# A change to a kernel

A Trainium2 kernel in raw Bass. Each change is traced through the code before it is run; then its result is given, and at the end why.

## The inputs

From the reference program:

~~~python
D_MODEL = 1024
BATCH = 1
SEQ = 512
DEPTH = 2
D_MIX = D_MODEL
D_LRU = D_MIX // 2
H_LRU = 8
LRU_BLK = D_LRU // H_LRU
CONV_W = 4
LRU_C = 8.0
D_NSA = D_MIX - D_LRU
HEAD_DIM = 64
N_HEADS = D_NSA // HEAD_DIM
N_KV = 2
GROUP = N_HEADS // N_KV
KV_W = N_KV * HEAD_DIM
CMP_LEN = 32
CMP_STRIDE = 16
CMP_HID = 256
SLC_BLK = 64
SLC_TOPK = 16
WINDOW = 512
WIN_QBLK = 128
SLC_QBLK = 64
ROPE_THETA = 10000.0
EPS = 1e-6
NEG = -1e30
FORCE_BONUS = 1e4
SCALE = HEAD_DIM ** -0.5
D_IN = 2 * D_LRU + 2 * D_NSA + 6 * KV_W + 3 * N_HEADS
kernel_name = 'hymba_griffin_nsa_hybrid'
F32 = jnp.float32
_drawn_inputs = setup_inputs
def setup_inputs(seed: int = 0) -> dict:
    key = jax.random.key(seed)
    ks = jax.random.split(key, 20)
    nrm = lambda k, shape, scale: jax.random.normal(k, shape, dtype=F32) * scale
    u = jax.random.uniform(ks[7], (DEPTH, D_LRU), dtype=F32, minval=0.9, maxval=0.999)
    a0 = u ** (1.0 / LRU_C)
    return {
        'x': nrm(ks[0], (BATCH, SEQ, D_MODEL), 1.0),
        'norm_g': 1.0 + nrm(ks[1], (DEPTH, D_MODEL), 0.02),
        'w_in': nrm(ks[2], (DEPTH, D_MODEL, D_IN), D_MODEL ** -0.5),
        'conv_w': nrm(ks[3], (DEPTH, CONV_W, D_LRU), CONV_W ** -0.5),
        'conv_b': nrm(ks[4], (DEPTH, D_LRU), 0.02),
        'lru_wa': nrm(ks[5], (DEPTH, H_LRU, LRU_BLK, LRU_BLK), LRU_BLK ** -0.5),
        'lru_ba': nrm(ks[6], (DEPTH, D_LRU), 0.02),
        'lru_wi': nrm(ks[8], (DEPTH, H_LRU, LRU_BLK, LRU_BLK), LRU_BLK ** -0.5),
        'lru_bi': nrm(ks[9], (DEPTH, D_LRU), 0.02),
        'lru_lambda': jnp.log(a0) - jnp.log1p(-a0),
        'cmp_pos_k': nrm(ks[10], (DEPTH, CMP_LEN, HEAD_DIM), 0.1),
        'cmp_pos_v': nrm(ks[11], (DEPTH, CMP_LEN, HEAD_DIM), 0.1),
        'cmp_k_w1': nrm(ks[12], (DEPTH, CMP_LEN * HEAD_DIM, CMP_HID), (CMP_LEN * HEAD_DIM) ** -0.5),
        'cmp_k_w2': nrm(ks[13], (DEPTH, CMP_HID, HEAD_DIM), CMP_HID ** -0.5),
        'cmp_v_w1': nrm(ks[14], (DEPTH, CMP_LEN * HEAD_DIM, CMP_HID), (CMP_LEN * HEAD_DIM) ** -0.5),
        'cmp_v_w2': nrm(ks[15], (DEPTH, CMP_HID, HEAD_DIM), CMP_HID ** -0.5),
        'w_out': nrm(ks[16], (DEPTH, D_MIX, D_MODEL), D_MIX ** -0.5),
        'final_g': 1.0 + nrm(ks[17], (D_MODEL,), 0.02),
    }
def setup_inputs(seed=0):
    import zlib
    import numpy as np
    out = dict(_drawn_inputs(seed))
    spreads = {}
    factors = {'norm_g': 4.944,
     'lru_ba': 8.0,
     'lru_bi': 8.0,
     'cmp_pos_k': 8.0,
     'cmp_pos_v': 3.366,
     'final_g': 2.875}
    for name, (base, spread) in spreads.items():
        noise = np.random.default_rng([zlib.crc32(name.encode()), seed]).standard_normal(out[name].shape)
        drawn = base * np.exp(spread * noise) if base else spread * noise
        out[name] = __import__('jax').numpy.asarray(drawn.astype(out[name].dtype))
    for name, factor in factors.items():
        out[name] = (out[name] * factor).astype(out[name].dtype)
    return out
~~~

## The kernel

This version passes the check below. Parts that the changes do not touch are left out, as marked.

~~~python
from contextlib import ExitStack
import numpy as np
import concourse.bass as bass
from concourse import mybir
F32, F32R, BF16 = mybir.dt.float32, mybir.dt.float32r, mybir.dt.bfloat16
ALU, ACT, AX = mybir.AluOpType, mybir.ActivationFunctionType, mybir.AxisListType
P = 128
D_MODEL, SEQ, DEPTH = 1024, 512, 2
D_LRU = D_NSA = 512
LRU_BLK, CONV_W = 64, 4
HD, N_KV, GROUP = 64, 2, 4
CMP_LEN, CMP_STRIDE, CMP_HID = 32, 16, 256
EPS, BIG = 1e-6, 1e30
KT = D_MODEL // P
TT = SEQ // P
CT = D_LRU // P
NC = SEQ // CMP_STRIDE - CMP_LEN // CMP_STRIDE + 1
NPAIR = CMP_LEN // 2
NBLK = N_KV * NC
NCOL = NBLK + 2
HT = CMP_HID // P
COL_U, COL_GL, COL_Q, COL_GN = 0, 512, 1024, 1536
COL_KC, COL_VC, COL_KS, COL_VS, COL_KW, COL_VW, COL_GATE = 2048, 2176, 2304, 2432, 2560, 2688, 2816
N_GATE, GATE_COLS = 24, 32
PG, PFG, PCW, PCB, PBA, PBI, PLAM, NPAR = 0, 16, 24, 56, 64, 72, 80, 88
N_STAGE, N_RING, N_PT, N_E, N_SWP = 4, 3, 3, 6, 2
N_PAIR_COL = 2 * P
FIRST_PIECES = (5, 6)
ROUND_PIECES = ((3,) * 4 + (2,) * 14 + (1,) * 6, (4,) * 4 + (3,) * 12 + (2,) * 8)
SECOND_PIECES, ROUND_AHEAD, TILE_GAP = 2, 2, 12
X_AHEAD, X_ON_ACT, N_WARM = 3, (3, 5, 7), 20
FIRST, SECOND, LAST = "kc", "vc", "vw"
GROUPS = [(0, 0), (0, 1), (0, 2), (1, 2), (1, 0), (1, 1), (2, 0), (2, 2), (2, 1), (3, 2), (3, 0), (3, 1)]
def group_order(i):
    return [group for group in GROUPS if group[0] == i]
def group_end(key):
    if key[0] == "C":
        return (key[1], 2) if key[2] == 1 else None
    return key[1:3] if key[3:] == (1, key[1]) else None
def probs_before(i, b, pair):
    if i == 0:
        return []
    if i == 1 or (i, b) == (2, 0):
        return [(i - 1, 0, pair), (i - 1, 1, pair)]
    return [(i, 0, pair)] if b else [(i - 1, 1, pair)]
def score_steps():
    steps = []
    for i in range(TT):
        heads = [(pair, r) for pair in range(2) for r in range(2)]
        if i < 2:
            n = 2 - i
            steps += [(i, (0, 1), tuple(heads[at:at + n])) for at in range(0, 4, n)]
        else:
            steps += [(i, (b,), (head,)) for b in range(2) for head in heads]
    return steps
def parts(step):
    return [(b, *head) for head in step[2] for b in step[1]]
def exp_parts(step, n):
    if len(step[1]) == 1:
        return [(0, n)]
    return [(at, g) for at, part in enumerate(parts(step)) if part[0] == n for g in range(N_KV)]
def tile_rounds():
    rounds = []
    for i, b in GROUPS:
        if b == 2:
            rounds.append([("C", i, pair) for pair in range(2)])
        elif i == 0:
            rounds += [] if b else [[("P", i, 0, pair, 0), ("P", i, 1, pair, 0)] for pair in range(2)]
        elif i == 1:
            rounds += [] if b else [[("P", i, c, pair, k) for k in range(2)] for pair in range(2) for c in range(2)]
        else:
            tiles = [("P", i, b, pair, k) for pair in range(2) for k in range(i + 1)]
            rounds += [tiles[at:at + 2] for at in range(0, len(tiles), 2)]
    return rounds
def attention(l):
    rounds = tile_rounds()
    pieces = [("F", ("Z", l, f"gn{r}"), p) for r in range(4) for p in range(KT)]
    pieces += [("F", ("OL", l, j), p) for j in range(KT // 2) for p in range(KT)]
    if l == DEPTH - 1:
        pieces += [("G", l, t, c, p) for t in range(TT - 1) for c in range(2) for p in range(CT)]
# ... lines 81 to 97 left out
        def put(st):
            nonlocal silus
            out.append(st)
            if st[0] == "SG":
                silus += 1
        def finish(n, i):
            due.setdefault(n, []).append(("Y", l, i))
            due.setdefault(n + 2, []).append(("YH", l, "n", i))
            due.setdefault(n + 5, []).append(("YL", l, "n", i))
# ... lines 107 to 144 left out
    turned = {key[1:4]: n for n, tiles in enumerate(rounds) for key in tiles if key[0] == "P"}
    def score(n):
        if not ahead:
            return []
        if any(turned[unit] > n for b, pair, _ in parts(ahead[0]) for unit in probs_before(ahead[0][0], b, pair)):
            return []
        return [ahead.pop(0)]
    def exps(step):
        return [("EX", l, step, n) for n in range(2)]
# ... lines 154 to 158 left out
    for n, tiles in enumerate(rounds):
# ... lines 160 to 167 left out
        due_coefs += [key[1:3] for key in tiles if key[0] == "P" and key[3:] == (1 if key[1] else 0, 0)]
# ... lines 169 to 179 left out
        def z(name, early=()):
            if early:
                s.extend([("ZP", l, name, 0, KT // 2), *((st[0], l, *st[1:]) for st in early), ("ZP", l, name, KT // 2, KT)])
            else:
                s.append(("ZP", l, name, 0, KT))
            s.extend([("Z", l, name), ("HI", l)])
        def c1(kv, *parts):
            s.extend(("C1", l, kv, part) for part in parts)
        def add(*steps):
            s.extend((st[0], l, *st[1:]) for st in steps)
# ... lines 190 to 247 left out
        first = score_steps()[0]
# ... lines 249 to 260 left out
def stem(name):
    return name.rstrip("0123")
def ends_chunk(st):
    return st[0] in ("Z", "ON") or (st[0] == "F" and st[2] == KT - 1)
def chunk_of(st):
    return st[1] if st[0] == "F" else st
class Plan:
# ... lines 268 to 270 left out
        for key, who in (("norm", "dve"), ("params", "dve"), ("pos", "dve"), (("rb", -1), "act")):
# ... lines 272 to 309 left out
        for at, st in enumerate(sched):
# ... lines 311 to 329 left out
        for key in self.steps:
# ... lines 331 to 339 left out
        self.turn_no = {key: n for n, key in enumerate(self.turns)}
        self.data = [key for key in self.turns if key[1] != "B"]
        self.data_no = {key: n for n, key in enumerate(self.data)}
        self.groups = [st[1:] for st in sched if st[0] == "O"]
        self.group_no = {key: n for n, key in enumerate(self.groups)}
# ... lines 345 to 348 left out
        for n, key in enumerate(self.loads):
# ... lines 350 to 352 left out
    def pieces(key):
        if key[0] in ("ON", "OT"):
            return 2
        return 2 if key[0] == "Z" and stem(key[2]) in ("q", "gn") else 1
    @staticmethod
    def z_keys(key):
        return [key] if key[0] == "Z" else [(key[0], key[1], 2 * key[2] + mm) for mm in range(2)]
    @staticmethod
    def use(uses, key, who, banks):
        def last(bank):
            return max((n for n, u in enumerate(uses) if u[2] == bank), default=-1)
        bank = min(range(banks), key=last)
        uses.append((key, who, bank, last(bank)))
    def freed(self, uses, n):
        who = uses[n][1]
        return who, sum(u[1] == who for u in uses[:n + 1])
def hybrid_trunk(nc, x, norm_g, w_in, conv_w, conv_b, lru_wa, lru_ba, lru_wi, lru_bi, lru_lambda,
# ... lines 370 to 374 left out
    rope_no, step_no, turn_no, data_no, group_no = plan.rope_no, plan.step_no, plan.turn_no, plan.data_no, plan.group_no
    ctx = ExitStack()
    with ctx:
        def sb(name, shape, dt=F32):
            return ctx.enter_context(nc.sbuf_tensor(name, shape, dt))
        def sem(name):
            return ctx.enter_context(nc.semaphore(name))
        def psum(name, n):
            return [ctx.enter_context(nc.psum_tensor(f"{name}{k}", [P, SEQ], F32)) for k in range(n)]
# ... lines 384 to 389 left out
        probsT = sb("probsT", [P, N_PT + 1, SEQ])
        q_st = sb("q_st", [P, 8, SEQ], F32R)
        k_st = sb("k_st", [P, 2, 2, SEQ], F32R)
        v_sb = sb("v_sb", [P, 2, TT, P])
        silu_g = sb("silu_g", [P, 4, SEQ])
        cosT, sinT = sb("cosT", [P, SEQ]), sb("sinT", [P, SEQ])
        ident, ones = sb("ident", [P, P]), sb("ones", [P, P])
        ident_b, causal_b = sb("ident_b", [P, 2, P], BF16), sb("causal_b", [P, 2, P], BF16)
        E = sb("E", [P, N_E, SEQ])
        swp = sb("swp", [P, N_SWP, SEQ])
        rstd, pick = sb("rstd", [P, SEQ]), sb("pick", [P, N_GATE])
        gate_w = sb("gate_w", [P, KT, GATE_COLS])
        upad = sb("upad", [P, SEQ + CONV_W - 1])
        cmpb = sb("cmpb", [P, NPAIR * NCOL])
        w_gates = sb("w_gates", [P, CT, 2 * LRU_BLK])
        w2 = sb("w2", [P, 2, HT, HD])
        par, posT = sb("par", [P, NPAR]), sb("posT", [P, 2, DEPTH, NPAIR])
        hb, hid = sb("hb", [P, HT, NCOL]), sb("hid", [P, HT, NBLK])
        halves, fold = sb("halves", [P, CMP_HID]), sb("fold", [P, NCOL])
        kc_bd, vc_sb = sb("kc_bd", [P, N_KV * NC]), sb("vc_sb", [NC, N_KV, HD])
        mask_c, row_ok = sb("mask_c", [P, TT, NC]), sb("row_ok", [P, TT])
        gates = sb("gates", [P, TT, N_GATE])
        mn, rs, coef = sb("mn", [P, 2, N_KV, 4]), sb("rs", [P, 2, 2, 8]), sb("coef", [P, 8])
        mnc, rsc = sb("mnc", [P, TT, 8]), sb("rsc", [P, TT, 8])
        soft = sb("soft", [P, 5, 8])
        nsp, psp = sb("nsp", [P, 8]), sb("psp", [P, 8])
        hba, hbi = sb("hba", [P, 8]), sb("hbi", [P, 8])
        ms, mhalf, rt = sb("ms", [P, TT]), sb("mhalf", [P, TT]), sb("rt", [P, TT])
        x_sq, table = sb("x_sq", [P, TT]), sb("table", [P, 1])
        par_row, pos_row = E[:, 0, 0:P], E[:, 0, P:2 * P]
        flat = cmpb[:, :].rearrange("p (j c) -> p j c", c=NCOL)
        sc = cmpb[:, 0:TT * 8 * NC].rearrange("p (i h c) -> p i h c", i=TT, c=NC)
        fin_sq, fin_ms, fin_rt = sb("fin_sq", [P, TT, 2]), sb("fin_ms", [P, TT]), sb("fin_rt", [P, TT])
        x_tok = probs[:, :, :].rearrange("p (t a) n -> p t (a n)", t=TT)
        dump = [E[:, 2:4, :], E[:, 4:6, :], silu_g[:, 0:2, :], silu_g[:, 2:4, :]]
        sq_tmp, sq_acc, spread_c = swp[:, 0, :], upad[:, CONV_W - 1:], upad[:, CONV_W - 1:]
        diag = probs[:, 0, :]
        UC, A = [probs[:, 0, :], probs[:, 1, :]], [probs[:, 2, :], probs[:, 3, :]]
        M, IU = [probs[:, 4, :], probs[:, 5, :]], [probs[:, 6, :], probs[:, 7, :]]
        THR, THI, TH, SQ = (probsT[:, n, :] for n in range(4))
        wide_c = probsT[:, N_PT, :]
        yn_hi, yn_lo = q_st[:, 0:GROUP, :], q_st[:, GROUP:2 * GROUP, :]
        z_ps, s_ps, t_ps = psum("z_ps", 2), psum("s_ps", 2), psum("t_ps", 2)
# ... lines 433 to 443 left out
        a_full, a_dve, a_act = sem("a_full"), sem("a_dve"), sem("a_act")
# ... lines 445 to 456 left out
        min_ok, exp_ok, coef_ok, spread_ok, o_done = sem("min_ok"), sem("exp_ok"), sem("coef_ok"), sem("spread_ok"), sem("o_done")
        pt_act, pt_dve, pv_done = sem("pt_act"), sem("pt_dve"), sem("pv_done")
# ... lines 459 to 463 left out
        N_CONST = 7
        def wait_x(eng, m):
            on_act = sum(k in X_ON_ACT for k in range(m + 1))
            if m in X_ON_ACT:
                eng.wait_ge(x_copied_act, on_act)
            else:
                eng.wait_ge(x_copied, m + 1 - on_act)
        def wait_z(eng, key):
            before = plan.z[z_no[key]][3]
            if before >= 0:
                who, count = plan.freed(plan.z, before)
                eng.wait_ge(z_free[who], count)
        def wait_aux(eng, key):
            before = plan.aux[aux_no[key]][3]
            if before >= 0:
                who, count = plan.freed(plan.aux, before)
                eng.wait_ge(a_free[who], count)
        def z_bank(key):
            return z_banks[plan.z[z_no[key]][2]]
        def aux_bank(key):
            return aux_banks[plan.aux[aux_no[key]][2]]
        def e_slot(key):
            return E[:, e_no[key] % N_E, :]
        def stage_of(key):
            return stage[:, load_no[key] % N_STAGE, :]
        def gate_part(key):
            return stage_of(key)[:, 0:KT * GATE_COLS].rearrange("p (k n) -> p k n", k=KT)
        def hi_count(n):
            return sum(key[2] != "gate" for key in plan.split[:n + 1])
        def split_into(n):
            key, slot = plan.split[n], n % N_RING
            if key[0] == "OT":
                return [h[:, 2 * key[2]:2 * key[2] + 2, :].rearrange("p a n -> p (a n)") for h in (h_hi, h_lo)]
            return [w_hi[:, slot, :], w_lo[:, slot, :]]
        def fin_half(t, c):
            return xT[:, c * CT:(c + 1) * CT, t * P:(t + 1) * P]
        def per_layer(things, l):
            return len(things) // DEPTH * l
        def wait_low(eng, n):
            eng.wait_ge(lo_dve, n + 1)
        def prob_cols(i, b):
            return b * (i + 1) * P if i < 2 else 0
        def wait_turned(eng, key):
            d = data_no[key]
            eng.wait_ge(pt_dve if d % 2 else pt_act, d // 2 + 1)
        def wait_turn_bank(eng, n):
            if n >= 2:
                old = plan.turns[n - 2]
                if old[1] == "B":
                    eng.wait_ge(spread_ok, plan.coef_no[(old[0], old[2], old[3])] + 1)
                else:
                    wait_turned(eng, old)
        def o_bank(l, i, b):
            return o_banks[group_no[(l, i, b)] % 2]
# ... lines 518 to 533 left out
        def x_part(eng, c):
            cols = slice(c * 2 * P, (c + 1) * 2 * P)
            eng.dma_start(x_tok[:, :, cols], x[0].rearrange("(t p) n -> p t n", p=P)[:, :, cols]).then_inc(x_in[c], 16)
        def chunk_done(n):
            return z_no[plan.z_keys(plan.split[n])[-1]] + 1
# ... lines 539 to 646 left out
            def link(ins):
                links[0] += 1
                ins.then_inc(pool_link, 1)
                pool.wait_ge(pool_link, links[0])
# ... lines 651 to 680 left out
            def add_square(tag, m):
                n = tag * KT + m
                pool.wait_ge(squared, n + 1)
                if m == 0:
                    pool.tensor_copy(sq_acc, sq_tmp).then_inc(sq_added, 1)
                else:
                    pool.wait_ge(sq_added, n)
                    pool.tensor_tensor(sq_acc, sq_acc, sq_tmp, ALU.add).then_inc(sq_added, 1)
            def root(tag):
                if tag < 0:
                    pool.wait_ge(x_mean, 1)
                else:
                    pool.wait_ge(a_dve, plan.freed(plan.aux, aux_no[("ss", tag)])[1])
                pool.tensor_tensor(rt[:, :], ms[:, :], mhalf[:, :], ALU.pow).then_inc(root_ok, 1)
# ... lines 695 to 718 left out
        def _(act):
            def split_hi(n):
                key = plan.split[n]
                if key[2] == "gate":
                    return
                act.wait_ge(staged[load_no[key] % N_STAGE], plan.staged_at[key])
                if key[0] == "OT":
                    act.wait_ge(z_full, z_no[("Z", key[1], f"gn{GROUP - 1}")] + 1)
                elif n >= N_RING:
                    act.wait_ge(z_full, chunk_done(n - N_RING))
                act.activation(split_into(n)[0], stage_of(key), ACT.Copy).then_inc(hi_split, 1)
            def norm_tile(tag, m):
                n = tag * KT + m
                if tag + 1 < DEPTH:
                    col = PG + KT + n
                    act.activation(h_hi[:, m, :], xT[:, m, :], ACT.Copy, scale=par[:, col:col + 1]).then_inc(h_hi_ok, 1)
                if n >= 1:
                    act.wait_ge(sq_added, n)
                act.activation(sq_tmp, xT[:, m, :], ACT.Square).then_inc(squared, 1)
            def rstd_in(tag):
                act.wait_ge(a_full, aux_no[("rb", tag)] + 1)
                act.activation(rstd[:, :], aux_bank(("rb", tag))[:, :], ACT.Copy).then_inc(a_act, 1)
            def evicted(l, name):
                act.wait_ge(z_dve, plan.freed(plan.z, z_no[("Z", l, name)])[1])
# ... lines 743 to 748 left out
            def x_squares(t):
                act.activation(dump[t].rearrange("p a n -> p (a n)"), x_tok[:, t, :], ACT.Square,
                               accum_out=x_sq[:, t:t + 1]).then_inc(x_squared, 1)
# ... lines 752 to 767 left out
            for st in sched:
# ... lines 769 to 824 left out
                elif kind == "C1E":
                    key = ("C1", *st[1:])
                    act.wait_ge(a_full, aux_no[key] + 1)
                    act.activation(halves[:, :], aux_bank(key)[:, 0:CMP_HID], ACT.Copy).then_inc(a_act, 1)
                elif kind == "SILUT":
                    c = 2 * st[1] + st[2]
                    act.wait_ge(hid_in, c + 1)
                    act.activation(hid[:, :, :], hb[:, :, 0:NBLK], ACT.Tanh, scale=0.5).then_inc(hid_tanh, 1)
                elif kind == "RHI":
                    _, l, name = st
                    act.wait_ge(rot_ok, rope_no[(l, name)] + 1)
                    if l >= 1 and name == "ks":
                        act.wait_ge(s_full, N_KV * per_layer(plan.steps, l))
                    if stem(name) == "q":
                        hi = q_st[:, int(name[-1]), :]
# ... lines 840 to 843 left out
                elif kind == "TURNE":
                    _, l, name = st
                    act.wait_ge(a_full, aux_no[("TURN", l, name)] + 1)
                    if l >= 1:
                        act.wait_ge(pv_done, per_layer(plan.data, l))
                    if name == "gate":
                        act.activation(gates[:, :, :], a_ps[:, 0:TT * N_GATE].rearrange("p (t n) -> p t n", t=TT),
                                       ACT.Tanh, scale=0.5).then_inc(a_act, 1)
                    else:
                        act.activation(v_sb[:, 0 if name == "vs" else 1, :, :],
                                       a_ps[:, :].rearrange("p (t n) -> p t n", t=TT), ACT.Copy).then_inc(a_act, 1)
                elif kind == "CS1":
                    act.wait_ge(cs_sub, st[1] + 1)
                    act.activation(sc[:, :, :, :], sc[:, :, :, :], ACT.Exp, scale=-1.0).then_inc(cs_exp, 1)
                elif kind == "EX":
                    _, l, step, half = st
# ... lines 860 to 870 left out
                    for at, g in exp_parts(step, half):
                        b, pair, r = places[at]
                        col, c0 = 2 * (2 * pair + r) + g, prob_cols(i, b)
                        act.wait_ge(min_ok, N_KV * m + g + 1)
                        act.activation(probs[:, 4 * pair + 2 * g + r, c0:c0 + W], s_ps[g][:, at * W:(at + 1) * W], ACT.Exp, scale=-1.0,
                                       bias=mn[:, m % 2, g, at:at + 1], accum_out=rs[:, i % 2, b, col:col + 1]).then_inc(exp_ok, 1)
                elif kind == "T":
                    key = (st[1], *st[2])
                    if key[1] != "B" and data_no[key] % 2 == 0:
                        n, d, rows = turn_no[key], data_no[key], P if key[1] == "P" else NC
                        act.wait_ge(t_full, n + 1)
                        if d >= N_PT:
                            act.wait_ge(pv_done, d - N_PT + 1)
                        act.activation(probsT[0:rows, d % N_PT, :], t_ps[n % 2][0:rows, :], ACT.Copy).then_inc(pt_act, 1)
                    elif key[1] == "B":
                        l, _, i, b = key
                        act.wait_ge(t_full, turn_no[key] + 1)
                        if b == 1:
                            act.wait_ge(o_done, group_no[(l, i, 0)] + 1)
                        elif i == 0:
                            act.wait_ge(conv_ok, CT * (l + 1))
                        else:
                            act.wait_ge(o_done, group_no[(l, i - 1, 1)] + 1)
                        act.activation(spread_c, t_ps[turn_no[key] % 2][:, :], ACT.Copy).then_inc(spread_ok, 1)
                elif kind == "ON":
                    act.wait_ge(x_new, KT * st[1] + 2 * st[2] + 2)
                    norm_tile(st[1], 2 * st[2] + 1)
                elif kind == "GE":
                    _, l, t, c = st
                    act.wait_ge(z_full, z_no[("G", l, t, c)] + 1)
                    act.activation(swp[:, c, :], z_bank(("G", l, t, c))[:, :], ACT.Square, scale=D_MODEL ** -0.5,
                                   accum_out=fin_sq[:, t, c:c + 1]).then_inc(fin_squared, 1)
                elif kind == "FSCALE":
                    t = st[2]
                    act.wait_ge(fin_root, t + 1)
                    act.wait_ge(fin_read, 2 * t + 1)
                    act.activation(fin_half(t, 0), fin_half(t, 0), ACT.Copy, scale=fin_rt[:, t:t + 1]).then_inc(fin_act, 1)
        @block.vector
        def _(dve):
            links = [0]
            def link(ins):
                links[0] += 1
                ins.then_inc(dve_link, 1)
                dve.wait_ge(dve_link, links[0])
            def h_low(tag, m):
                n = (tag + 1) * KT + m
                dve.wait_ge(h_hi_ok, n + 1)
                dve.scalar_tensor_tensor(out=h_lo[:, m, :], in0=xT[:, m, :], scalar=par[:, PG + n:PG + n + 1],
                                         in1=h_hi[:, m, :].bitcast(F32), op0=ALU.mult, op1=ALU.subtract).then_inc(h_lo_ok, 1)
# ... lines 920 to 932 left out
            def mean_square(tag):
                dve.wait_ge(a_full, aux_no[("ss", tag)] + 1)
                dve.tensor_scalar(ms[:, :], aux_bank(("ss", tag))[:, 0:TT], 1.0 / D_MODEL, EPS, ALU.mult, ALU.add).then_inc(a_dve, 1)
            def diagonal(tag):
                dve.wait_ge(root_ok, tag + 2)
                for t in range(TT):
                    ins = dve.tensor_scalar(diag[:, t * P:(t + 1) * P], ident[:, :], rt[:, t:t + 1], None, ALU.mult)
                ins.then_inc(diag_ok, 1)
            def wait_e(key):
                n = e_no[key]
                if n < N_E:
                    return
                l, name = plan.e[n - N_E]
                if (l, name) in rope_no:
                    dve.wait_ge(rope_lo, rope_no[(l, name)] + 1)
                elif name in ("kc", "vc"):
                    dve.wait_ge(flat_ok, 2 * l + (name == "vc") + 1)
                    dve.wait_ge(flat_act, 2 * l + (name == "vc") + 1)
                elif name in ("vs", "vw", "gate"):
                    dve.wait_ge(a_full, aux_no[("TURN", l, name)] + 1)
                elif stem(name) in ("gl", "gn"):
                    dve.wait_ge(silu_ok, plan.silus[(l, name)] + 1)
                elif stem(name) == "y":
                    dve.wait_ge(ynsa_lo, TT * l + int(name[-1]) + 1)
# ... lines 957 to 976 left out
            def lambda_in():
                dve.wait_ge(a_dve, 3)
                dve.tensor_scalar(hba[:, :], par[:, PBA:PBA + 8], 0.5, None, ALU.mult)
                dve.tensor_scalar(hbi[:, :], par[:, PBI:PBI + 8], 0.5, None, ALU.mult)
                link(dve.tensor_scalar(LG, lam, -1.0, None, ALU.mult))
                dve.tensor_tensor(soft[:, 1, :], lam, LG, ALU.max).then_inc(lam_ok, 1)
# ... lines 983 to 998 left out
            def x_copy(m):
                dve.wait_ge(x_turned, m + 1)
                dve.tensor_copy(xT[:, m, :], x_banks[m % X_AHEAD][:, :]).then_inc(x_copied, 1)
# ... lines 1002 to 1023 left out
            def spread(v):
                return v[:, :, :].rearrange("p i (h a) -> p (i h) a", a=1).to_broadcast([P, TT * 8, NC])
            for st in sched:
# ... lines 1027 to 1059 left out
                    def tap(j):
                        c = PCW + (CONV_W * l + j) * CT + t
                        return upad[:, j:j + SEQ], par[:, c:c + 1]
# ... lines 1063 to 1101 left out
                elif kind == "SILU1":
                    _, l, kv = st
                    key = ("C1T", l, kv)
                    dve.wait_ge(a_full, aux_no[key] + 1)
                    dve.tensor_copy(hb[:, :, :], aux_bank(key)[:, 0:HT * NCOL].rearrange("p (m c) -> p m c", m=HT)).then_inc(a_dve, 1)
                    dve.wait_ge(a_dve, plan.freed(plan.aux, aux_no[key])[1])
                    for m in range(HT):
                        ins = dve.tensor_scalar(hb[:, m, 0:NBLK], hb[:, m, 0:NBLK], hb[:, m, NBLK:NBLK + 1], None, ALU.add)
# ... lines 1110 to 1115 left out
                elif kind == "HIDE":
                    _, l, kv = st
                    key = ("HID", l, kv)
                    bank = aux_bank(key)
                    dve.wait_ge(a_full, aux_no[key] + 1)
                    if kv == 0:
                        dve.tensor_scalar(kc_bd[0:HD, 0:NC], bank[0:HD, 0:NC], 0.5, None, ALU.mult)
                        dve.tensor_scalar(kc_bd[HD:P, NC:2 * NC], bank[HD:P, NC:2 * NC], 0.5, None, ALU.mult).then_inc(a_dve, 1)
                    else:
                        dve.tensor_scalar(vc_sb[:, :, :], bank[0:NC, 0:P].rearrange("p (g d) -> p g d", g=N_KV), 0.5, None,
                                          ALU.mult).then_inc(a_dve, 1)
                elif kind == "CMPE":
                    _, l, name = st
                    key, r = ("CMP", l, name), int(name[-1])
                    dve.wait_ge(a_full, aux_no[key] + 1)
                    dve.tensor_tensor(sc[:, :, 2 * r:2 * r + 2, :],
                                      aux_bank(key)[:, 0:TT * N_KV * NC].rearrange("p (i g c) -> p i g c", i=TT, g=N_KV),
                                      mask_c[:, :, :].rearrange("p i (a c) -> p i a c", a=1).to_broadcast([P, TT, N_KV, NC]),
                                      ALU.add).then_inc(a_dve, 1)
                elif kind == "ROPE":
                    _, l, name = st
# ... lines 1137 to 1158 left out
                elif kind == "CS1":
                    l = st[1]
                    dve.wait_ge(a_dve, plan.freed(plan.aux, aux_no[("CMP", l, "q3")])[1])
                    link(dve.tensor_reduce(mnc[:, :, :], sc[:, :, :, :], AX.X, ALU.min))
                    dve.tensor_tensor(sc3, sc3, spread(mnc), ALU.subtract).then_inc(cs_sub, 1)
# ... lines 1164 to 1174 left out
                elif kind == "MX":
                    _, l, step, g = st
                    m, many, W = step_no[(l, *step)], len(parts(step)), P * (step[0] + 1)
                    if g == 0 and m >= 2:
                        dve.wait_ge(exp_ok, plan.exps[m - 1])
                    dve.wait_ge(s_full, N_KV * m + g + 1)
                    dve.tensor_reduce(mn[:, m % 2, g, 0:many], s_ps[g][:, 0:many * W].rearrange("p (h w) -> p h w", h=many),
                                      AX.X, ALU.min).then_inc(min_ok, 1)
                elif kind == "T":
                    key = (st[1], *st[2])
                    if key[1] != "B" and data_no[key] % 2 == 1:
                        n, d, rows = turn_no[key], data_no[key], P if key[1] == "P" else NC
                        dve.wait_ge(t_full, n + 1)
                        if d >= N_PT:
                            dve.wait_ge(pv_done, d - N_PT + 1)
                        dve.tensor_copy(probsT[0:rows, d % N_PT, :], t_ps[n % 2][0:rows, :]).then_inc(pt_dve, 1)
                elif kind == "K":
                    _, l, i, b = st
                    dve.wait_ge(exp_ok, plan.exps_of[(l, i, b, 1)])
                    before = plan.coef_no[(l, i, b)] - 1
                    if before >= 0:
                        l0, i0, b0 = plan.coefs[before]
                        dve.wait_ge(t_full, turn_no[(l0, "B", i0, b0)] + 1)
                    link(dve.reciprocal(coef[:, :], rs[:, i % 2, b, :]))
                    gate = gates[:, i, :].rearrange("p (g r b) -> p b r g", g=N_KV, b=3)[:, 1 + b, :, :]
# ... lines 1200 to 1202 left out
                    dve.tensor_copy(wide_c.rearrange("p (h a) -> p h a", a=HD), c).then_inc(coef_ok, 1)
                elif kind == "O":
                    _, l, i, b = st
                    y = e_slot((l, f"y{i}"))
                    if b < 2:
                        dve.wait_ge(spread_ok, plan.coef_no[(l, i, b)] + 1)
                    dve.wait_ge(pv_done, data_no[(l, "P", i, b, 1, i) if b < 2 else (l, "C", i, 1)] + 1)
                    before = group_order(i).index((i, b))
                    if before == 0:
                        wait_e((l, f"y{i}"))
                    else:
                        dve.wait_ge(o_done, group_no[(l, *group_order(i)[before - 1])] + 1)
                    if before == 0 and b < 2:
                        dve.tensor_tensor(y, o_bank(l, i, b)[:, :], spread_c, ALU.mult).then_inc(o_done, 1)
                    elif before == 0:
                        dve.tensor_copy(y, o_bank(l, i, b)[:, :]).then_inc(o_done, 1)
                    elif b == 2:
                        dve.tensor_tensor(y, y, o_bank(l, i, b)[:, :], ALU.add).then_inc(o_done, 1)
                    else:
                        link(dve.tensor_tensor(spread_c, o_bank(l, i, b)[:, :], spread_c, ALU.mult))
                        dve.tensor_tensor(y, y, spread_c, ALU.add).then_inc(o_done, 1)
                elif kind == "Y":
                    _, l, i = st
                    e = e_slot((l, f"y{i}")).rearrange("p (r q) -> p r q", r=GROUP)
                    dve.wait_ge(silu_ok, plan.silus[(l, "gn3")] + 1)
                    dve.wait_ge(o_done, group_no[(l, *group_order(i)[-1])] + 1)
                    dve.scalar_tensor_tensor(out=e, in0=e, scalar=0.5, in1=silu_g[:, :, i * P:(i + 1) * P],
                                             op0=ALU.mult, op1=ALU.mult).then_inc(ynsa_ok, 1)
# ... lines 1231 to 1252 left out
                elif kind == "FSCALE":
                    t = st[2]
                    dve.wait_ge(fin_root, t + 1)
                    dve.wait_ge(fin_read, 2 * t + 2)
                    dve.tensor_scalar(fin_half(t, 1), fin_half(t, 1), fin_rt[:, t:t + 1], None, ALU.mult).then_inc(fin_dve, 1)
        @block.tensor
        def _(pe):
            def z_piece(key, p):
# ... lines 1261 to 1265 left out
                if key[0] == "Z":
                    out, at, k, first, last = key, p * P, p, p == 0, p == KT - 1
                    x_hi, x_lo = h_hi[:, k, :], h_lo[:, k, :]
                    if key[2] == FIRST:
                        if l >= 1 and p == 0:
                            pe.wait_ge(o_done, per_layer(plan.groups, l))
                        pe.wait_ge(h_lo_ok, KT * l + k + 1)
                else:
# ... lines 1274 to 1285 left out
            def gate_chunk(key):
                n = split_no[key]
                bank = z_bank(key)
                wait_low(pe, n)
                wait_z(pe, key)
                for step in range(KT // 4):
                    for j in range(4):
                        k = 4 * step + j
                        ins = pe.matmul(bank[j * GATE_COLS:(j + 1) * GATE_COLS, :], gate_w[:, k, :], xT[:, k, :],
                                        start=(step == 0), stop=(step == KT // 4 - 1), skip_group_check=True)
                ins.then_inc(z_full, 1)
# ... lines 1297 to 1315 left out
            def sum_squares(tag):
                wait_aux(pe, ("ss", tag))
                pe.wait_ge(o_done, per_layer(plan.groups, tag + 1))
                pe.wait_ge(exp_ok, plan.exps[per_layer(plan.steps, tag + 1)])
                pe.wait_ge(sq_added, KT * (tag + 1))
                for t in range(TT):
                    ins = pe.matmul(aux_bank(("ss", tag))[:, t:t + 1], sq_acc[:, t * P:(t + 1) * P], ones[:, 0:1], start=True, stop=True)
                ins.then_inc(a_full, 1)
            def spread_rstd(tag):
                wait_aux(pe, ("rb", tag))
                pe.wait_ge(diag_ok, tag + 2)
                pe.matmul(aux_bank(("rb", tag))[:, :], ones[:, :], diag, start=True, stop=True).then_inc(a_full, 1)
            def scores(l, step):
                i, branches, heads = step
# ... lines 1330 to 1332 left out
                if m == per_layer(plan.steps, l):
                    pe.wait_ge(consts, N_CONST)
                    pe.wait_ge(a_dve, plan.freed(plan.aux, aux_no[("CMP", l, "q3")])[1])
                    pe.wait_ge(rope_hi, rope_no[(l, "q3")] + 1)
                    pe.wait_ge(rope_lo, rope_no[(l, "q3")] + 1)
# ... lines 1338 to 1355 left out
            def turn(key):
# ... lines 1357 to 1359 left out
                if key[1] == "P":
                    _, _, i, b, pair, k = key
                    c0 = prob_cols(i, b) + k * P
                    if k == 0:
                        pe.wait_ge(exp_ok, plan.exps_of[(l, i, b, pair)])
                    for j in range(4):
                        ins = pe.transpose(bank[:, j * P:(j + 1) * P], probs[:, 4 * pair + j, c0:c0 + P], ident[:, :])
                elif key[1] == "C":
                    _, _, i, pair = key
                    pe.wait_ge(cs_ok, l + 1)
                    for j in range(4):
                        ins = pe.transpose(bank[0:NC, j * P:(j + 1) * P], sc[:, i, 2 * (2 * pair + j % 2) + j // 2, :], ident[:, :])
                else:
                    _, _, i, b = key
                    pe.wait_ge(coef_ok, plan.coef_no[(l, i, b)] + 1)
                    for r in range(GROUP):
                        ins = pe.transpose(bank[:, r * P:(r + 1) * P], wide_c[:, r * P:(r + 1) * P], ident[:, :])
                ins.then_inc(t_full, 1)
            def weigh(key):
                l, d = key[0], data_no[key]
                wait_turned(pe, key)
                if key[1] == "P":
                    _, _, i, b, pair, k = key
                    last = pair == 1 and k == i
                else:
                    _, _, i, pair = key
                    b, k, last = 2, 0, pair == 1
                first = pair == 0 and k == 0
                group = group_no[(l, i, b)]
                if first and group >= 2:
                    pe.wait_ge(o_done, group - 1)
                if first and group - per_layer(plan.groups, l) < 2:
                    pe.wait_ge(z_dve, plan.freed(plan.z, z_no[("Z", l, LAST)])[1])
                    pe.wait_ge(a_act, plan.freed(plan.aux, aux_no[("TURN", l, LAST)])[1])
                for g in range(N_KV):
                    if b < 2:
                        v, rows = v_sb[:, b, k, g * HD:(g + 1) * HD], P
                    else:
                        v, rows = vc_sb[:, g, :], NC
                    ins = pe.matmul(o_bank(l, i, b)[g * HD:(g + 1) * HD, pair * N_PAIR_COL:(pair + 1) * N_PAIR_COL], v,
                                    probsT[0:rows, d % N_PT, g * 2 * P:(g + 1) * 2 * P],
                                    start=first, stop=last, skip_group_check=True)
                ins.then_inc(pv_done, 1)
            def turn_x(m):
                if m % 2 == 0:
                    pe.wait_ge(x_in[m // 2], 16)
                if m >= X_AHEAD:
                    wait_x(pe, m - X_AHEAD)
                for t in range(TT):
                    ins = pe.transpose(x_banks[m % X_AHEAD][:, t * P:(t + 1) * P], x_tok[:, t, m * P:(m + 1) * P], ident[:, :])
                ins.then_inc(x_turned, 1)
            def turn_params():
                pe.wait_ge(par_in, 16 * 9)
                pe.transpose(aux_bank("params")[:, 0:NPAR], par_row[0:NPAR, :], ident[0:NPAR, 0:NPAR]).then_inc(a_full, 1)
                wait_aux(pe, "pos")
                n_pos = 2 * DEPTH * NPAIR
                pe.transpose(aux_bank("pos")[:, 0:n_pos], pos_row[0:n_pos, :], ident[0:n_pos, 0:n_pos]).then_inc(a_full, 1)
            n_norm = DEPTH * KT
            pe.wait_ge(first_consts, 1)
            for _ in range(N_WARM):
                pe.transpose(o_ps[:, 0:P], ident[:, :], ident[:, :])
            pe.wait_ge(norm_in, 16)
            pe.transpose(aux_bank("norm")[:, 0:n_norm], par_row[0:n_norm, :], ident[0:n_norm, 0:n_norm]).then_inc(a_full, 1)
            for st in sched:
                kind = st[0]
# ... lines 1425 to 1444 left out
                elif kind == "GATES":
# ... lines 1446 to 1450 left out
                    for h in range(2):
                        if n >= 1:
                            pe.wait_ge(gates_read, 4 * n - 2 + 2 * h)
                        rows = slice(h * LRU_BLK, (h + 1) * LRU_BLK)
                        pe.matmul(t_ps[h][:, :], w_gates[rows, t, :], UC[t % 2][rows, :], start=True, stop=True).then_inc(gates_full, 1)
                elif kind == "C1":
                    _, l, kv, part = st
# ... lines 1458 to 1525 left out
_INS = ["x", "norm_g", "w_in", "conv_w", "conv_b", "lru_wa", "lru_ba", "lru_wi", "lru_bi", "lru_lambda",
        "cmp_pos_k", "cmp_pos_v", "cmp_k_w1", "cmp_k_w2", "cmp_v_w1", "cmp_v_w2", "w_out", "final_g"]
def rope_tables():
    inv = np.float32(1.0) / np.float32(10000.0) ** (np.arange(0, HD, 2, dtype=np.float32) / np.float32(HD))
    ang = (np.arange(SEQ, dtype=np.float32)[:, None] * inv[None, :].astype(np.float32)).astype(np.float32)
    c, s = np.cos(ang).T.astype(np.float32), np.sin(ang).T.astype(np.float32)
    return np.ascontiguousarray(np.concatenate([c] * 4)), np.ascontiguousarray(np.concatenate([s, -s] * 2))
def kernel(**inputs):
    import concourse.bacc as bacc
    from concourse.bass_utils import run_bass_kernel_spmd
    nc = bacc.Bacc("TRN2", target_bir_lowering=False, num_devices=1)
    arrays, args = {}, []
    named = [(name, np.ascontiguousarray(inputs[name])) for name in _INS]
    for name, a in [*named, *zip(("rope_cos", "rope_sin"), rope_tables())]:
        arrays[f"in_{name}"] = a
        args.append(nc.dram_tensor(f"in_{name}", a.shape, mybir.dt.from_np(a.dtype), kind="ExternalInput").ap())
    args.append(nc.dram_tensor("out", (1, SEQ, D_MODEL), F32, kind="ExternalOutput").ap())
    hybrid_trunk(nc, *args)
    return run_bass_kernel_spmd(nc, [arrays], core_ids=[0]).results[0]["out"]
~~~

## The check

Each version is built for the chip and then run in the instruction-level simulator with its race detector on. The run must end, and the outputs must be finite and agree with the reference within bounds. A version can fail by a data race, a semaphore race, a deadlock, NaN or inf, wrong values, a read of memory that it has not written, or a refusal by the build. The simulator fills memory that was never written with NaN and refuses most reads of bytes that still belong to an earlier tile.

## Change 1, to the kernel above

~~~diff
--- before.py
+++ after.py
@@ -16,6 +16,7 @@
 CT = D_LRU // P
 NC = SEQ // CMP_STRIDE - CMP_LEN // CMP_STRIDE + 1
 NPAIR = CMP_LEN // 2
+NCP = 32
 NBLK = N_KV * NC
 NCOL = NBLK + 2
 HT = CMP_HID // P
@@ -26,7 +27,7 @@
 N_STAGE, N_RING, N_PT, N_E, N_SWP = 4, 3, 3, 6, 2
 N_PAIR_COL = 2 * P
 FIRST_PIECES = (5, 6)
-ROUND_PIECES = ((3,) * 4 + (2,) * 14 + (1,) * 6, (4,) * 4 + (3,) * 12 + (2,) * 8)
+ROUND_PIECES = ((3,)*4+(2,)*14+(1,)*4, (4,)*4+(3,)*12+(2,)*6)
 SECOND_PIECES, ROUND_AHEAD, TILE_GAP = 2, 2, 12
 X_AHEAD, X_ON_ACT, N_WARM = 3, (3, 5, 7), 20
 FIRST, SECOND, LAST = "kc", "vc", "vw"
@@ -35,7 +36,7 @@
     return [group for group in GROUPS if group[0] == i]
 def group_end(key):
     if key[0] == "C":
-        return (key[1], 2) if key[2] == 1 else None
+        return (key[1], 2)
     return key[1:3] if key[3:] == (1, key[1]) else None
 def probs_before(i, b, pair):
     if i == 0:
@@ -60,18 +61,17 @@
         return [(0, n)]
     return [(at, g) for at, part in enumerate(parts(step)) if part[0] == n for g in range(N_KV)]
 def tile_rounds():
-    rounds = []
-    for i, b in GROUPS:
-        if b == 2:
-            rounds.append([("C", i, pair) for pair in range(2)])
-        elif i == 0:
-            rounds += [] if b else [[("P", i, 0, pair, 0), ("P", i, 1, pair, 0)] for pair in range(2)]
-        elif i == 1:
-            rounds += [] if b else [[("P", i, c, pair, k) for k in range(2)] for pair in range(2) for c in range(2)]
+    tiles = []
+    for i in range(TT):
+        kinds = [b for j, b in GROUPS if j == i]
+        if i < 2:
+            both = [[("P", i, b, pair, k) for k in range(i + 1)] for pair in range(2) for b in range(2)]
+            own = [tile for unit in both for tile in unit]
         else:
-            tiles = [("P", i, b, pair, k) for pair in range(2) for k in range(i + 1)]
-            rounds += [tiles[at:at + 2] for at in range(0, len(tiles), 2)]
-    return rounds
+            own = [("P", i, b, pair, k) for b in range(2) for pair in range(2) for k in range(i + 1)]
+        at = {0: 0, 1: len(own) // 2, 2: len(own)}[kinds.index(2)]
+        tiles += own[:at] + [("C", i)] + own[at:]
+    return [tiles[at:at + 2] for at in range(0, len(tiles), 2)]
 def attention(l):
     rounds = tile_rounds()
     pieces = [("F", ("Z", l, f"gn{r}"), p) for r in range(4) for p in range(KT)]
@@ -399,14 +399,14 @@
         swp = sb("swp", [P, N_SWP, SEQ])
         rstd, pick = sb("rstd", [P, SEQ]), sb("pick", [P, N_GATE])
         gate_w = sb("gate_w", [P, KT, GATE_COLS])
-        upad = sb("upad", [P, SEQ + CONV_W - 1])
+        upad, spread_b = sb("upad", [P, SEQ + CONV_W - 1]), sb("spread_b", [P, SEQ])
         cmpb = sb("cmpb", [P, NPAIR * NCOL])
         w_gates = sb("w_gates", [P, CT, 2 * LRU_BLK])
         w2 = sb("w2", [P, 2, HT, HD])
         par, posT = sb("par", [P, NPAR]), sb("posT", [P, 2, DEPTH, NPAIR])
         hb, hid = sb("hb", [P, HT, NCOL]), sb("hid", [P, HT, NBLK])
         halves, fold = sb("halves", [P, CMP_HID]), sb("fold", [P, NCOL])
-        kc_bd, vc_sb = sb("kc_bd", [P, N_KV * NC]), sb("vc_sb", [NC, N_KV, HD])
+        kc_bd, vc_sb = sb("kc_bd", [P, N_KV * NC]), sb("vc_sb", [N_KV * NCP, HD])
         mask_c, row_ok = sb("mask_c", [P, TT, NC]), sb("row_ok", [P, TT])
         gates = sb("gates", [P, TT, N_GATE])
         mn, rs, coef = sb("mn", [P, 2, N_KV, 4]), sb("rs", [P, 2, 2, 8]), sb("coef", [P, 8])
@@ -418,11 +418,12 @@
         x_sq, table = sb("x_sq", [P, TT]), sb("table", [P, 1])
         par_row, pos_row = E[:, 0, 0:P], E[:, 0, P:2 * P]
         flat = cmpb[:, :].rearrange("p (j c) -> p j c", c=NCOL)
-        sc = cmpb[:, 0:TT * 8 * NC].rearrange("p (i h c) -> p i h c", i=TT, c=NC)
+        sc_wide = cmpb[:, 0:TT * 8 * NCP].rearrange("p (i h c) -> p i h c", i=TT, c=NCP)
+        sc = sc_wide[:, :, :, 0:NC]
         fin_sq, fin_ms, fin_rt = sb("fin_sq", [P, TT, 2]), sb("fin_ms", [P, TT]), sb("fin_rt", [P, TT])
         x_tok = probs[:, :, :].rearrange("p (t a) n -> p t (a n)", t=TT)
         dump = [E[:, 2:4, :], E[:, 4:6, :], silu_g[:, 0:2, :], silu_g[:, 2:4, :]]
-        sq_tmp, sq_acc, spread_c = swp[:, 0, :], upad[:, CONV_W - 1:], upad[:, CONV_W - 1:]
+        sq_tmp, sq_acc, spread_c = swp[:, 0, :], upad[:, CONV_W - 1:], [upad[:, CONV_W - 1:], spread_b[:, :]]
         diag = probs[:, 0, :]
         UC, A = [probs[:, 0, :], probs[:, 1, :]], [probs[:, 2, :], probs[:, 3, :]]
         M, IU = [probs[:, 4, :], probs[:, 5, :]], [probs[:, 6, :], probs[:, 7, :]]
@@ -877,7 +878,7 @@
                 elif kind == "T":
                     key = (st[1], *st[2])
                     if key[1] != "B" and data_no[key] % 2 == 0:
-                        n, d, rows = turn_no[key], data_no[key], P if key[1] == "P" else NC
+                        n, d, rows = turn_no[key], data_no[key], P if key[1] == "P" else N_KV * NCP
                         act.wait_ge(t_full, n + 1)
                         if d >= N_PT:
                             act.wait_ge(pv_done, d - N_PT + 1)
@@ -885,13 +886,13 @@
                     elif key[1] == "B":
                         l, _, i, b = key
                         act.wait_ge(t_full, turn_no[key] + 1)
-                        if b == 1:
-                            act.wait_ge(o_done, group_no[(l, i, 0)] + 1)
-                        elif i == 0:
+                        if i >= 1:
+                            act.wait_ge(o_done, group_no[(l, i - 1, b)] + 1)
+                        elif b == 0:
                             act.wait_ge(conv_ok, CT * (l + 1))
-                        else:
-                            act.wait_ge(o_done, group_no[(l, i - 1, 1)] + 1)
-                        act.activation(spread_c, t_ps[turn_no[key] % 2][:, :], ACT.Copy).then_inc(spread_ok, 1)
+                        elif l >= 1:
+                            act.wait_ge(o_done, group_no[(l - 1, TT - 1, b)] + 1)
+                        act.activation(spread_c[b], t_ps[turn_no[key] % 2][:, :], ACT.Copy).then_inc(spread_ok, 1)
                 elif kind == "ON":
                     act.wait_ge(x_new, KT * st[1] + 2 * st[2] + 2)
                     norm_tile(st[1], 2 * st[2] + 1)
@@ -1122,8 +1123,9 @@
                         dve.tensor_scalar(kc_bd[0:HD, 0:NC], bank[0:HD, 0:NC], 0.5, None, ALU.mult)
                         dve.tensor_scalar(kc_bd[HD:P, NC:2 * NC], bank[HD:P, NC:2 * NC], 0.5, None, ALU.mult).then_inc(a_dve, 1)
                     else:
-                        dve.tensor_scalar(vc_sb[:, :, :], bank[0:NC, 0:P].rearrange("p (g d) -> p g d", g=N_KV), 0.5, None,
-                                          ALU.mult).then_inc(a_dve, 1)
+                        for g in range(N_KV):
+                            ins = dve.tensor_scalar(vc_sb[g * NCP:g * NCP + NC, :], bank[0:NC, g * HD:(g + 1) * HD], 0.5, None, ALU.mult)
+                        ins.then_inc(a_dve, 1)
                 elif kind == "CMPE":
                     _, l, name = st
                     key, r = ("CMP", l, name), int(name[-1])
@@ -1183,7 +1185,7 @@
                 elif kind == "T":
                     key = (st[1], *st[2])
                     if key[1] != "B" and data_no[key] % 2 == 1:
-                        n, d, rows = turn_no[key], data_no[key], P if key[1] == "P" else NC
+                        n, d, rows = turn_no[key], data_no[key], P if key[1] == "P" else N_KV * NCP
                         dve.wait_ge(t_full, n + 1)
                         if d >= N_PT:
                             dve.wait_ge(pv_done, d - N_PT + 1)
@@ -1206,21 +1208,21 @@
                     y = e_slot((l, f"y{i}"))
                     if b < 2:
                         dve.wait_ge(spread_ok, plan.coef_no[(l, i, b)] + 1)
-                    dve.wait_ge(pv_done, data_no[(l, "P", i, b, 1, i) if b < 2 else (l, "C", i, 1)] + 1)
+                    dve.wait_ge(pv_done, data_no[(l, "P", i, b, 1, i) if b < 2 else (l, "C", i)] + 1)
                     before = group_order(i).index((i, b))
                     if before == 0:
                         wait_e((l, f"y{i}"))
                     else:
                         dve.wait_ge(o_done, group_no[(l, *group_order(i)[before - 1])] + 1)
                     if before == 0 and b < 2:
-                        dve.tensor_tensor(y, o_bank(l, i, b)[:, :], spread_c, ALU.mult).then_inc(o_done, 1)
+                        dve.tensor_tensor(y, o_bank(l, i, b)[:, :], spread_c[b], ALU.mult).then_inc(o_done, 1)
                     elif before == 0:
                         dve.tensor_copy(y, o_bank(l, i, b)[:, :]).then_inc(o_done, 1)
                     elif b == 2:
                         dve.tensor_tensor(y, y, o_bank(l, i, b)[:, :], ALU.add).then_inc(o_done, 1)
                     else:
-                        link(dve.tensor_tensor(spread_c, o_bank(l, i, b)[:, :], spread_c, ALU.mult))
-                        dve.tensor_tensor(y, y, spread_c, ALU.add).then_inc(o_done, 1)
+                        link(dve.tensor_tensor(spread_c[b], o_bank(l, i, b)[:, :], spread_c[b], ALU.mult))
+                        dve.tensor_tensor(y, y, spread_c[b], ALU.add).then_inc(o_done, 1)
                 elif kind == "Y":
                     _, l, i = st
                     e = e_slot((l, f"y{i}")).rearrange("p (r q) -> p r q", r=GROUP)
@@ -1365,10 +1367,11 @@
                     for j in range(4):
                         ins = pe.transpose(bank[:, j * P:(j + 1) * P], probs[:, 4 * pair + j, c0:c0 + P], ident[:, :])
                 elif key[1] == "C":
-                    _, _, i, pair = key
+                    i = key[2]
                     pe.wait_ge(cs_ok, l + 1)
-                    for j in range(4):
-                        ins = pe.transpose(bank[0:NC, j * P:(j + 1) * P], sc[:, i, 2 * (2 * pair + j % 2) + j // 2, :], ident[:, :])
+                    for r in range(GROUP):
+                        heads = sc_wide[:, i, N_KV * r:N_KV * (r + 1), :].rearrange("p h c -> p (h c)")
+                        ins = pe.transpose(bank[0:N_KV * NCP, r * P:(r + 1) * P], heads, ident[:, :])
                 else:
                     _, _, i, b = key
                     pe.wait_ge(coef_ok, plan.coef_no[(l, i, b)] + 1)
@@ -1382,8 +1385,7 @@
                     _, _, i, b, pair, k = key
                     last = pair == 1 and k == i
                 else:
-                    _, _, i, pair = key
-                    b, k, last = 2, 0, pair == 1
+                    i, b, pair, k = key[2], 2, 0, 0
                 first = pair == 0 and k == 0
                 group = group_no[(l, i, b)]
                 if first and group >= 2:
@@ -1391,14 +1393,17 @@
                 if first and group - per_layer(plan.groups, l) < 2:
                     pe.wait_ge(z_dve, plan.freed(plan.z, z_no[("Z", l, LAST)])[1])
                     pe.wait_ge(a_act, plan.freed(plan.aux, aux_no[("TURN", l, LAST)])[1])
-                for g in range(N_KV):
-                    if b < 2:
-                        v, rows = v_sb[:, b, k, g * HD:(g + 1) * HD], P
-                    else:
-                        v, rows = vc_sb[:, g, :], NC
-                    ins = pe.matmul(o_bank(l, i, b)[g * HD:(g + 1) * HD, pair * N_PAIR_COL:(pair + 1) * N_PAIR_COL], v,
-                                    probsT[0:rows, d % N_PT, g * 2 * P:(g + 1) * 2 * P],
-                                    start=first, stop=last, skip_group_check=True)
+                bank = o_bank(l, i, b)
+                if b == 2:
+                    for g in range(N_KV):
+                        rows = slice(g * NCP, g * NCP + NC)
+                        ins = pe.matmul(bank[g * HD:(g + 1) * HD, :], vc_sb[rows, :], probsT[rows, d % N_PT, :],
+                                        start=True, stop=True, skip_group_check=True)
+                else:
+                    for g in range(N_KV):
+                        ins = pe.matmul(bank[g * HD:(g + 1) * HD, pair * N_PAIR_COL:(pair + 1) * N_PAIR_COL],
+                                        v_sb[:, b, k, g * HD:(g + 1) * HD], probsT[:, d % N_PT, g * 2 * P:(g + 1) * 2 * P],
+                                        start=first, stop=last, skip_group_check=True)
                 ins.then_inc(pv_done, 1)
             def turn_x(m):
                 if m % 2 == 0:
~~~

### Trace

1. The diff, hunk by hunk.
 - `NCP = 32`; the tails of `ROUND_PIECES` shrink.
 - `group_end` and `tile_rounds`: one C tile per query block, tiles paired across units.
 - Buffers: new `spread_b`; `vc_sb` becomes [64, 64]; `sc` becomes a strided view of `sc_wide`; `spread_c` becomes two buffers.
 - ACT and DVE `T`: C copies take 64 rows. The ACT `B` waits are rewritten.
 - `HIDE`: two writes into `vc_sb`. `O`: `spread_c[b]`, and `(l, "C", i)`.
 - PE: C transposes are two heads wide, and the C `weigh` contracts 31 rows at partitions 0 and 32.

2. Tile list by hand.
 - i=0: `kinds` = [0,1,2], `own` has 4 tiles, C0 goes last: indices 0-4.
 - i=1: [2,0,1], C1 at 5, P at 6-13.
 - i=2: [0,2,1], 12 own, `at` = 6: b0 at 14-19, C2 at 20, b1 at 21-26.
 - i=3: C3 at 27, P at 28-43.

 The 44 tiles make 22 rounds. `ROUND_PIECES` has 4+14+4 = 22 and 4+12+6 = 22 entries, so the lengths agree.

3. Do groups still finish in `GROUPS` order? Ends fall at index 2 (0,0), 3 (0,1), 4 (0,2), 5 (1,2), 11 (1,0), 13 (1,1), 19 (2,0), 20 (2,2), 26 (2,1), 27 (3,2), 35 (3,0), 43 (3,1). That is `GROUPS` exactly, so `group_order(i)` and bank parity agree, provided each `O` is queued in end order. Blocks 0 and 1 interleave two groups, 0/1 and 4/5, which have opposite parity and so different banks. At most two groups are open at once.

4. Can `weigh` deadlock? It waits `o_done >= group - 1`.
 - C1 is group 3, in round 2 beside C0, and needs group 1, (0,1). That group's last tile is in round 1; its coefficients fall due in round 0 (`key[3:] == (0, 0)`).
 - In the old order C0 in round 2 needed (0,0), with the same due round and last-tile round.
 - First tile of (2,1), index 21, round 10: needs group 6, (2,0), last tile in round 9, coefficient due at index 17, round 8.
 - First tile of (3,0), index 28, round 14: needs (2,1), last tile in round 13, due at index 24, round 12.

 All have the two-round lag that C0 already had. The lines of `attention` that place `K`, `B` and `O` are left out, so whether both round-0 coefficients come in time for C1 cannot be read. No cycle appears in the printed lines; this stays an open risk.

5. Are the `B` waits sufficient? `spread_c[b]` is read, and sometimes rewritten, only in `O(l,i,b)`.
 - `B(i,b)` with i >= 1 waits for `O(i-1,b)`, the previous user of that buffer.
 - (0,0) keeps `conv_ok`, since buffer 0 is still `upad`.
 - (1,0,1) waits for `O(0,3,1)`.
 - (0,0,1) meets a fresh buffer.

 The removed wait of b=1 on `O(i,0)` protected only the shared buffer. `wide_c` is protected separately, by the `t_full` wait in `K`. The last group to use `upad` is `O(3,0)`, and `add_square` overwrites it only behind `squared`, which ACT raises after its `x_new` wait. Each buffer's reuse is covered.

6. Layout of `sc_wide`. 4*8*32 = 1024 columns; `cmpb` has 16*64 = 1024. It fits to the last column. Merging (i h) stays legal because the i stride, 256, is 8 times the h stride, 32; the sub-view has three free dims, and merges to two.

7. Who writes the pad column of each head? Head k's pad is flat column 32k+31, thus c = 31 or 63 in `flat`. Column 31 is a block column (62 blocks). Column 63 is the second of the two extra columns. `flat_in` is left out, but `C1E` copies all 128 rows of the C1 bank into `halves`, and `fold` is [128, 64]: this fits two sets of 64 flat columns as stationary operand, column 63 included. `SILU1` also copies all 64 columns of `hb`. So the passing program evidently consumed column 63. Stale pads are finite and land in rows 31 and 63 of the transpose, which the matmul rows 0-30 and 32-62 skip.

8. Are the pads ordered? PE consumed `flat` in C1 before CMP and the later C turns, and each turn waits `cs_ok`. The next layer overwrites `cmpb` under waits whose lines are left out. The wide read includes the old region and ends at the same `t_full` increment.

9. Head mapping. Old: column j of pair read head 2*(2*pair + j%2) + j//2, so h = 2r+g. New: block r transposes heads 2r and 2r+1; g lands on rows 32g. The matmul over `probsT[rows, d % N_PT, :]` gives columns r*128+q for all four r, the old output columns. For r = 3: heads 6 and 7, PSUM columns 384-511. Correct.

10. Operand legality. `vc_sb[32:63]` and `probsT[32:63]` both start at partition 32 with K = 31; the output starts at 0 or 64 with M = 64. The Trainium skill's TensorE page takes row position from the operands' start and column position from the output's, at multiples of 32. N = 512 fp32 is one bank. DVE writes start at partitions 0 and 32, reading PSUM from 0; the start quadrants of input and output are treated separately by the skill's held rule.

11. Do the two row tiles collide in one bank? g=0 writes quadrants 0-1, g=1 quadrants 2-3. The skill's PSUM page quotes AWS that different row tiles cannot access one bank together, but its measured collision is per bank and quadrant, and different quadrants run clean between engines. Both `start=True` flags clear only their own quadrants. The remaining doubt is how strictly the simulator models this.

12. `HIDE`: two DVE writes, the increment on the second. VectorE is a strict FIFO and the second starts after the first drains, so `a_dve` covers both. The bank read [0:31, 0:128] is the same region.

13. Copies and rings. C copies write 64 rows of slot d%3 from 64 transposed rows; all of them are written. `pv_done` per tile rises once per `weigh`, and `(l, "C", i)` is a valid `data_no` key. `per_layer(plan.data, l)` gives 44. `spread_b` costs 2 KiB and `vc_sb` shrinks by 256 bytes; the space total cannot be formed.

14. Weighing. No fault follows from printed lines. The riskiest new access is the pad column of `sc_wide`; it is closed by the 128-row copy in `C1E` and by matmul rows that skip it. The unseen coefficient placement and the row tiles in one bank leave some doubt. The version is expected to pass.

Verdict before the run: it passes the check (chance of passing: 77 in 100).

### Result

The version passed the check.

## Why change 1 passed

A near version failed with a data race:

~~~text
PsumBankConflict: PSUM bank conflict (core 0): PE WRITE(o_ps0) and the earlier PE WRITE(o_ps0) both use PSUM bank 6, partitions 0-31, and nothing orders them: the earlier instruction is PE instruction #723 and engine PE is only synchronized with PE instructions through #697. PSUM collision: two Tensor Engine matmuls from different row tiles (stationary operands at SBUF partitions 0 and 64, tiling mode 32x64) write the same PSUM bank quadrant (partitions 0-63 and 0-63) without ordering. The PE array runs different row tiles of one tiling mode concurrently; on trn2 this is NRT error 1004 (PSUM_COLLISION) at 4 or more fp32 columns per matmul and silently wrong sums at 1-2 columns.
[cut]
~~~

From that version to this one (the hunks that bear on the fault; 7 others are left out):

~~~diff
--- before.py
+++ after.py
@@ -407,5 +407,5 @@
         hb, hid = sb("hb", [P, HT, NCOL]), sb("hid", [P, HT, NBLK])
         halves, fold = sb("halves", [P, CMP_HID]), sb("fold", [P, NCOL])
-        kc_bd, vc_sb = sb("kc_bd", [P, N_KV * NC]), sb("vc_sb", [P, HD])
+        kc_bd, vc_sb = sb("kc_bd", [P, N_KV * NC]), sb("vc_sb", [N_KV * NCP, HD])
         mask_c, row_ok = sb("mask_c", [P, TT, NC]), sb("row_ok", [P, TT])
         gates = sb("gates", [P, TT, N_GATE])
@@ -1124,7 +1124,6 @@
                         dve.tensor_scalar(kc_bd[HD:P, NC:2 * NC], bank[HD:P, NC:2 * NC], 0.5, None, ALU.mult).then_inc(a_dve, 1)
                     else:
-                        for at in range(4):
-                            g = at % N_KV
-                            ins = dve.tensor_scalar(vc_sb[at * NCP:at * NCP + NC, :], bank[0:NC, g * HD:(g + 1) * HD], 0.5, None, ALU.mult)
+                        for g in range(N_KV):
+                            ins = dve.tensor_scalar(vc_sb[g * NCP:g * NCP + NC, :], bank[0:NC, g * HD:(g + 1) * HD], 0.5, None, ALU.mult)
                         ins.then_inc(a_dve, 1)
                 elif kind == "CMPE":
@@ -1371,7 +1370,7 @@
                     i = key[2]
                     pe.wait_ge(cs_ok, l + 1)
-                    for pair in range(2):
-                        heads = sc_wide[:, i, 4 * pair:4 * pair + 4, :].rearrange("p h c -> p (h c)")
-                        ins = pe.transpose(bank[:, pair * P:(pair + 1) * P], heads, ident[:, :])
+                    for r in range(GROUP):
+                        heads = sc_wide[:, i, N_KV * r:N_KV * (r + 1), :].rearrange("p h c -> p (h c)")
+                        ins = pe.transpose(bank[0:N_KV * NCP, r * P:(r + 1) * P], heads, ident[:, :])
                 else:
                     _, _, i, b = key
@@ -1397,11 +1396,8 @@
                 bank = o_bank(l, i, b)
                 if b == 2:
-                    by_pair = bank[:, :].rearrange("p (a r q) -> p r a q", a=2, r=2)
-                    for r in range(2):
-                        for g in range(N_KV):
-                            rows = slice((2 * r + g) * NCP, (2 * r + g) * NCP + NC)
-                            ins = pe.matmul(by_pair[g * HD:(g + 1) * HD, r, :, :], vc_sb[rows, :],
-                                            probsT[rows, d % N_PT, 0:2 * P].rearrange("p (a q) -> p a q", a=2),
-                                            start=(r == 0), stop=(r == 1), skip_group_check=True)
+                    for g in range(N_KV):
+                        rows = slice(g * NCP, g * NCP + NC)
+                        ins = pe.matmul(bank[g * HD:(g + 1) * HD, :], vc_sb[rows, :], probsT[rows, d % N_PT, :],
+                                        start=True, stop=True, skip_group_check=True)
                 else:
                     for g in range(N_KV):
~~~

The likeliest break is the C `weigh`, where two row tiles write one bank. These lines keep it right: `rows = slice(g * NCP, g * NCP + NC)` with `bank[g * HD:(g + 1) * HD, :]`. g=0 has its stationary operand at partition 0 and writes quadrants 0 and 1. g=1 has it at 32 and writes quadrants 2 and 3. The transpose puts all four r side by side in 512 columns, so each quadrant gets one matmul from one row tile.

The near version packed four heads onto 128 rows and looped over r. With `rows = slice((2 * r + g) * NCP, ...)`, g=0 used row tile 0 for r=0 and 64 for r=1, both writing partitions 0-63 of the same bank. Their columns differed, and nothing ordered them. The message gives exactly that: partitions 0 and 64, mode 32x64, o_ps0.

The deciding rule is in the message and in the Trainium skill's PSUM page: two TensorE writes from different row tiles of one tiling mode into one bank and quadrant collide. AWS's sentence on that page is stricter, forbidding one bank at the same time to different row tiles. The page's clean runs on different quadrants pair different engines, so this TensorE pair on a chip is not run.

The trace in hindsight. The forecast was right. Step 11 decided it: it asked whether the two row tiles meet in one bank and closed the question by quadrants, while owning that the clean measurement is "between engines". The recount agrees: 5+9+13+17 = 44 tiles, 22 rounds, 1024 columns of `cmpb`, 256 bytes saved in `vc_sb`.

Step 4 rested on the left-out placement in `attention`. Step 7 inferred the use of column 63 from the shapes of `halves` and `fold`, and step 8 left the next layer's waits unseen. The pass settles these for the simulator, along with how strictly it models row tiles; the chip stays open.

To carry over. When a change packs small matmuls at different stationary start partitions into one PSUM bank, list row tile and output quadrants for each: unordered writes from different row tiles of one tiling mode must not share a bank and quadrant, even in disjoint columns.
